# A change to a kernel

A Trainium2 kernel in Tile. Each change is traced through the code before it is run; then its result is given, and at the end why.

## The inputs

From the reference program:

~~~python
D_MODEL = 2048
BATCH = 1
SEQ = 1024
DEPTH = 1
D_MIX = D_MODEL
RWKV_W = D_MIX // 2
HGRN_W = D_MIX - RWKV_W
RWKV_HEAD = 64
RWKV_HEADS = RWKV_W // RWKV_HEAD
HGRN_EXPAND = 128
HGRN_HEADS = HGRN_W // HGRN_EXPAND
HGRN_DV = HGRN_W // HGRN_HEADS
DECAY_LORA = 96
A_LORA = 96
CHUNK = 64
NORM_EPS = 1e-6
LNX_EPS = 64e-5
N_RWKV_COLS = 4 * RWKV_W + DECAY_LORA + A_LORA
N_HGRN_COLS = 4 * HGRN_W
N_IN = N_RWKV_COLS + N_HGRN_COLS
kernel_name = "hymba_rwkv7_hgrn2_layer"
_first_inputs = setup_inputs
_narrow_inputs = setup_inputs
_drawn_inputs = setup_inputs
def setup_inputs(seed: int = 0) -> dict:
    key = jax.random.key(seed)
    ks = jax.random.split(key, 20)
    f32 = jnp.float32
    nrm = lambda k, s, sc: (jax.random.normal(k, s, f32) * sc)
    return {
        "x": nrm(ks[0], (BATCH, SEQ, D_MODEL), 1.0),
        "norm_g": 1.0 + nrm(ks[1], (DEPTH, D_MODEL), 0.02),
        "w_in": nrm(ks[2], (DEPTH, D_MODEL, N_IN), D_MODEL ** -0.5),
        "mu": jax.random.uniform(ks[3], (DEPTH, N_RWKV_COLS), f32, 0.0, 1.0),
        "w0": jax.random.uniform(ks[4], (DEPTH, RWKV_W), f32, -4.0, 0.0),
        "w2": nrm(ks[5], (DEPTH, DECAY_LORA, RWKV_W), 0.1),
        "a0": nrm(ks[6], (DEPTH, RWKV_W), 0.1),
        "a2": nrm(ks[7], (DEPTH, A_LORA, RWKV_W), 0.1),
        "k_k": 0.85 + nrm(ks[8], (DEPTH, RWKV_W), 0.02),
        "k_a": 1.0 + nrm(ks[9], (DEPTH, RWKV_W), 0.02),
        "r_k": nrm(ks[10], (DEPTH, RWKV_HEADS, RWKV_HEAD), 0.1),
        "lnx_w": 1.0 + nrm(ks[11], (DEPTH, RWKV_W), 0.02),
        "lnx_b": nrm(ks[12], (DEPTH, RWKV_W), 0.01),
        "hgrn_norm_g": 1.0 + nrm(ks[13], (DEPTH, HGRN_W), 0.02),
        "lb_param": nrm(ks[14], (DEPTH + 1, HGRN_W), 0.1),
        "w_out": nrm(ks[15], (DEPTH, D_MIX, D_MODEL), D_MIX ** -0.5),
        "final_g": 1.0 + nrm(ks[16], (D_MODEL,), 0.02),
    }
def setup_inputs(seed=0):
    import zlib
    import numpy as np
    out = dict(_first_inputs(seed))
    spreads = {}
    factors = {'a0': 4.554,
     'k_k': 8.0,
     'k_a': 8.0,
     'lnx_w': 8.0,
     'lnx_b': 8.0,
     'hgrn_norm_g': 7.459,
     'final_g': 2.899}
    for name, (base, spread) in spreads.items():
        noise = np.random.default_rng([zlib.crc32(name.encode()), seed]).standard_normal(out[name].shape)
        drawn = base * np.exp(spread * noise) if base else spread * noise
        out[name] = __import__('jax').numpy.asarray(drawn.astype(out[name].dtype))
    for name, factor in factors.items():
        out[name] = (out[name] * factor).astype(out[name].dtype)
    return out
def setup_inputs(seed=0):
    out = dict(_narrow_inputs(seed))
    wider = {'k_k': 11.39,
     'k_a': 3.76,
     'lnx_w': 5.09,
     'lnx_b': 10.34,
     'hgrn_norm_g': 4.25,
     'final_g': 3.26}
    for name, times in wider.items():
        mean = out[name].mean()
        out[name] = (mean + times * (out[name] - mean)).astype(out[name].dtype)
    return out
def setup_inputs(seed=0):
    import zlib
    import numpy as np
    out = dict(_drawn_inputs(seed))
    spreads = {}
    factors = {}
    for name, (base, spread) in spreads.items():
        noise = np.random.default_rng([zlib.crc32(name.encode()), seed]).standard_normal(out[name].shape)
        drawn = base * np.exp(spread * noise) if base else spread * noise
        out[name] = __import__('jax').numpy.asarray(drawn.astype(out[name].dtype))
    for name, factor in factors.items():
        out[name] = (out[name] * factor).astype(out[name].dtype)
    return out
~~~

## The kernel

This version passes the check below. Parts that the changes do not touch are left out, as marked.

~~~python
# ... lines 1 to 4 stand in the diff
import concourse.tile as tile
from concourse import mybir
F32 = mybir.dt.float32
F32R = mybir.dt.float32r
U8 = mybir.dt.uint8
AF = mybir.ActivationFunctionType
ALU = mybir.AluOpType
AX = mybir.AxisListType
P = 128
T = 1024
D = 2048
W = 1024
HT = 512
NK = D // P
NP = 8
LORA = 96
KS = 8
# ... lines 22 to 30 left out
CID, CBU, CPB, CPK, CBO, CO2, CRS, CIQ, NCST = 0, 128, 256, 512, 768, 896, 898, 1410, 1666
LEVELS = (1, 2, 4, 8, 16, 32)
def shape_constants():
# ... lines 34 to 36 left out
    hs, ss = (p // 32) % 2, 32 * (p // 64) + p % 32
    c[:, CBU : CBU + P] = hs[:, None] == (p // 64)[None, :]
    t = np.arange(64)
    for base, s in ((CPB, ss), (CPK, p % 64)):
        le = s[:, None] <= t[None, :]
        lt = s[:, None] < t[None, :]
        c[:, base : base + 256] = np.concatenate([le, lt, lt, le], axis=1)
    c[:, CBO : CBO + P] = (p // 64)[:, None] == (p // 64)[None, :]
    c[:, CO2 : CO2 + 2] = (p // 64)[:, None] == np.arange(2)[None, :]
    c[:, CRS : CRS + HT] = (np.arange(HT) % 64 != 0)[None, :]
# ... lines 47 to 53 stand in the diff
        lo = 2 * b * (u // b)
        m[:, P + 64 * l : P + 64 * (l + 1)] = (p[:, None] >= lo) & (p[:, None] < lo + b)
    return c, m
# ... lines 57 to 62 stand in the diff
    def constants(self, cst, msk, vecs):
        nc, cp = self.nc, self.cp
        self.cst = cp.tile([P, CIQ], F32, name="cst")
        self.csrc = cst
        self.msk = cp.tile([P, P + 64 * len(LEVELS)], U8, name="msk")
# ... lines 68 to 74 stand in the diff
        v = self.vec
        self.omu = cp.tile([P, 34], F32, name="omu")
        nc.vector.tensor_scalar(self.omu[:, 0:32], v[:, VMU : VMU + 32], -1.0, 1.0, op0=ALU.mult, op1=ALU.add)
        nc.vector.tensor_scalar(self.omu[:, 32:34], v[:, VMWD : VMWD + 2], -1.0, 1.0, op0=ALU.mult, op1=ALU.add)
        self.hw0 = cp.tile([P, NP], F32, name="hw0")
        self.ha0 = cp.tile([P, NP], F32, name="ha0")
        self.hka = cp.tile([P, NP], F32, name="hka")
        self.oka = cp.tile([P, NP], F32, name="oka")
        self.hhn = cp.tile([P, NP], F32, name="hhn")
        for dst, off in ((self.hw0, VW0), (self.ha0, VA0), (self.hka, VKA), (self.hhn, VHN)):
# ... lines 85 to 95 left out
        lb = cp.tile([P, NP], F32, name="lb")
        nc.vector.tensor_tensor(lb, e[:, 0, :], mx, op=ALU.mult)
        self.fm = cp.tile([P, NP], F32, name="fm")
        self.fc = cp.tile([P, NP], F32, name="fc")
        nc.vector.tensor_scalar(self.fm, lb, -0.5, 0.5, op0=ALU.mult, op1=ALU.add)
        nc.vector.tensor_tensor(self.fc, lb, self.fm, op=ALU.add)
    def scan_state(self, ctx):
# ... lines 103 to 110 stand in the diff
        self.Bb = sp.tile([P, 8, P], F32, name="Bb")
        self.Kb = sp.tile([P, 8, P], F32, name="Kb")
        self.Vt = sp.tile([P, 8, P], F32, name="Vt")
# ... lines 114 to 120 stand in the diff
        return self.ps.tile([P, 512], F32, name=tag, tag=tag, bufs=bufs)
    def pg(self):
        return self.psum("g", 2)
    def pm(self):
        return self.psum("m", 3)
    def pc(self):
# ... lines 127 to 135 stand in the diff
            nc.gpsimd.tensor_copy(self.carry[:rows, col : col + 1], s[:rows, HT : HT + 1])
        else:
            nc.gpsimd.tensor_copy(s[:rows, 0:1], self.carry[:rows, col : col + 1])
        nc.vector.scalar_tensor_tensor(
            dst, ps[:rows, :], self.omu[:rows, col : col + 1], s[:rows, 0:HT], op0=ALU.mult, op1=ALU.add
        )
# ... lines 142 to 148 stand in the diff
            nc.scalar.activation(th, t, AF.Tanh, scale=0.5)
            nc.vector.scalar_tensor_tensor(t, th, 1.0, t, op0=ALU.add, op1=ALU.mult)
        return t
    def hgrn_evac(self, which, i, ps):
        nc = self.nc
        if which == 0:
            th = self.tmp("th", 2)
            nc.scalar.activation(th, ps, AF.Tanh, scale=0.5)
            f = self.tmp("hf")
            nc.vector.tensor_scalar(
                f, th, self.fm[:, i : i + 1], self.fc[:, i : i + 1], op0=ALU.mult, op1=ALU.add
            )
            k = self.tmp("hk")
            nc.vector.tensor_scalar(k, f, -1.0, 1.0, op0=ALU.mult, op1=ALU.add)
            return f, k
        if which == 1:
            q = self.sp.tile([P, 4, 192], F32, name="hq", tag="hq")
            nc.scalar.copy(q[:, :, 0:P], ps.rearrange("p (c t) -> p c t", c=4))
            return q
        if which == 2:
            v = self.tmp("hv")
            nc.scalar.copy(v, ps)
            return v
        th = self.tmp("th", 2)
        nc.scalar.activation(th, ps, AF.Tanh, scale=0.5)
        g = self.tmp("hg")
        nc.vector.scalar_tensor_tensor(g, th, 1.0, ps, op0=ALU.add, op1=ALU.mult)
        return g
    def hgrn_scan(self, i, half, f, k, q, v, g, y):
        nc, ident = self.nc, self.ident
        nch = 4
        cs = [slice(c * P, (c + 1) * P) for c in range(nch)]
        pt = self.pm()
        for c in range(nch):
            nc.tensor.transpose(pt[:, cs[c]], v[:, cs[c]], ident)
        vt = self.tmp("hvt")
        nc.scalar.copy(vt, pt)
        qp = self.tmp("hqp")
        nc.vector.tensor_tensor(
# ... lines 188 to 195 stand in the diff
            plv = pl[:, 0:384].rearrange("p (c n) -> p c n", c=2)
            for c in (0, 1):
                nc.tensor.matmul(plv[:, c, :], lhsT=k[:, cs[c0 + c]], rhs=q[:, c0 + c, :], start=True, stop=True)
            nc.vector.copy_predicated(
                AT[:, c0 : c0 + 2, :], self.msk[:, 0:P].unsqueeze(1).broadcast_to([P, 2, P]), plv[:, :, 0:P]
            )
            nc.vector.copy_predicated(
                AT[:, c0 : c0 + 2, :].rearrange("p c (u e) -> p c u e", e=2)[:, :, :, 1],
# ... lines 204 to 208 left out
        for l in range(1, 8):
# ... lines 210 to 215 left out
            nc.vector.tensor_tensor(
                kv[:, :, 0, :], kv[:, :, 0, :], tv[:, :, 1:2].broadcast_to([P, n, h]), op=ALU.mult
            )
            nc.vector.tensor_tensor(
                qv[:, :, 1, :], qv[:, :, 1, :], tv[:, :, 0:1].broadcast_to([P, n, h]), op=ALU.mult
            )
# ... lines 222 to 229 stand in the diff
            rows = P if b < 64 else 64
            for c in range(nch):
                nc.tensor.matmul(
                    pl[:rows, c * 64 : (c + 1) * 64],
                    lhsT=k[:, c * P : c * P + rows],
# ... lines 235 to 248 left out
        pk = self.pm()
        for c in range(nch):
            nc.tensor.transpose(pk[:, cs[c]], k[:, cs[c]], ident)
        kt = self.tmp("hkt", tag="hq")
        nc.scalar.copy(kt, pk)
        yield
        yield
# ... lines 256 to 265 stand in the diff
            )
        yield
        yield
        po = self.pm()
# ... lines 270 to 276 stand in the diff
            nc.scalar.activation(sq[:, cs[c]], po[:, cs[c]], AF.Square, accum_out=ss[:, c : c + 1])
        nc.gpsimd.tensor_scalar(ss[:, 0:nch], ss[:, 0:nch], 1.0 / P, NORM_EPS, op0=ALU.mult, op1=ALU.add)
        nc.gpsimd.tensor_tensor(ss[:, 4 : 4 + nch], ss[:, 0:nch], self.mhalf[:, 0:nch], op=ALU.pow)
        yield
# ... lines 281 to 283 left out
        on = self.tmp("on", tag="hv")
        for c in range(nch):
            nc.scalar.activation(on[:, cs[c]], po[:, cs[c]], AF.Copy, scale=ss[:, 4 + c : 5 + c])
        yield
        yield
        pt = self.pm()
        for c in range(nch):
# ... lines 291 to 297 stand in the diff
        col = slice(i * P, (i + 1) * P)
# ... lines 299 to 306 stand in the diff
        nc.scalar.activation(ksq, kk, AF.Square)
        yield
        yield
        yield
        pz = self.pm()
        nc.tensor.matmul(pz, lhsT=wa[:, 0, :], rhs=thwd, start=True, stop=True)
        thw = self.tmp("th", 2)
        nc.scalar.activation(thw, pz, AF.Tanh, scale=0.5, bias=one(self.hw0))
# ... lines 315 to 319 left out
        nc.scalar.activation(Em, G, AF.Exp, scale=0.5 * C0)
# ... lines 321 to 324 left out
        nc.scalar.activation(tha, pz, AF.Tanh, scale=0.5, bias=one(self.ha0))
# ... lines 326 to 352 left out
        nc.vector.scalar_tensor_tensor(ab, tha, 1.0, kk, op0=ALU.add, op1=ALU.mult)
        yield
        for h in (0, 1):
            hp = slice(64 * h, 64 * h + 64)
            nc.vector.tensor_tensor(
                Bb.rearrange("p c (b h t) -> p c b h t", b=2, h=2)[hp, :, :, h, :],
                ab.rearrange("p (c b t) -> p c b t", b=2, t=32)[hp],
                Em.rearrange("p (c b t) -> p c b t", b=2, t=32)[hp],
                op=ALU.mult,
            )
            yield
        nc.vector.tensor_tensor(AR[:, :, 0:4:3, :], par(r), Ev[:, :, :, 1:65], op=ALU.mult)
# ... lines 365 to 370 stand in the diff
            for c in range(4 * q, 4 * q + 4):
                nc.tensor.matmul(
                    pp[:, (c % 4) * P : (c % 4 + 1) * P], lhsT=Bb[:, c, :],
                    rhs=AR[:, c // 2, 2 * (c % 2) : 2 * (c % 2) + 2, :], start=True, stop=True,
                )
            for c in range(4 * q, 4 * q + 4):
                nc.vector.scalar_tensor_tensor(
                    PB[:, c, :], pp[:, (c % 4) * P : (c % 4 + 1) * P], D2[:, c : c + 1],
# ... lines 379 to 397 stand in the diff
            yield
        for q in (0, 1):
            pt = self.pm()
            for c in range(4 * q, 4 * q + 4):
                nc.tensor.transpose(pt[0:64, (c % 4) * P : (c % 4 + 1) * P], v[:, 64 * c : 64 * c + 64], ident)
            for h in (0, 1):
                nc.scalar.copy(
                    Vt[64 * h : 64 * h + 64, 4 * q : 4 * q + 4, 64 * h : 64 * h + 64],
# ... lines 406 to 440 left out
        for q in (0, 1):
            pt = self.pm()
# ... lines 443 to 447 left out
        for t in range(1, 32):
            w = sp.tile([P, 8, 32], F32, name="Xw")
            nc.vector.tensor_tensor(
                w[:, :, 0 : t + 1], X[:, :, 0 : t + 1],
                L[:, 0 : t + 1, t].unsqueeze(1).broadcast_to([P, 8, t + 1]), op=ALU.mult,
            )
            nc.vector.tensor_reduce(X[:, :, t : t + 1], w[:, :, 0 : t + 1], axis=AX.X, op=ALU.add)
# ... lines 455 to 478 stand in the diff
            for c in range(4 * q, 4 * q + 4):
                nc.tensor.transpose(pt[:, (c % 4) * P : (c % 4 + 1) * P], Bb[:, c, :], ident)
            for c in range(4 * q, 4 * q + 4):
                nc.scalar.activation(
                    Bt[:, c, :], pt[:, (c % 4) * P : (c % 4 + 1) * P], AF.Copy, scale=D2[:, c : c + 1]
# ... lines 484 to 486 left out
        for _ in range(XWAIT):
# ... lines 488 to 502 left out
        for c in range(8):
            nc.tensor.matmul(
                p2[0:32, 64 * c : 64 * c + 64], lhsT=Y1[:, c, :], rhs=self.Xh[:, c, :], start=True, stop=True
            )
        for e in (0, 1):
            nc.scalar.copy(
                TT[64 * (1 - e) : 64 * (1 - e) + 32, e::2, 64:P],
                p2[0:32, :].rearrange("p (j e t) -> p j e t", e=2, t=64)[:, :, e, :],
# ... lines 511 to 517 stand in the diff
            wc = Ep[:, c, 64:65]
            ps = self.pc()
            nc.tensor.matmul(ps[:, 0:P], lhsT=PK[:, c, :], rhs=Vt[:, c, :], start=True, stop=False)
            nc.tensor.matmul(ps[:, 0:P], lhsT=AR[:, c // 2, 2 * e : 2 * e + 2, :], rhs=S, start=False, stop=True)
            R = sp.tile([P, P], F32, name="R", bufs=2)
            nc.vector.tensor_copy(R, ps[:, 0:P])
            SW = sp.tile([P, P], F32, name="SW", bufs=2)
            nc.scalar.activation(SW, S, AF.Copy, scale=wc)
            yield
            pu = self.pc()
            nc.tensor.matmul(pu[:, 0:P], lhsT=TT[:, c, :], rhs=R, start=True, stop=True)
            U = sp.tile([P, P], F32, name="U", bufs=2)
            nc.vector.tensor_tensor(U, pu[:, 0:P], cst[:, CBU : CBU + P], op=ALU.mult)
            pq = self.pc()
            nc.tensor.matmul(pq[:, 0:P], lhsT=Kt[:, c, :], rhs=Vt[:, c, :], start=True, stop=False)
            yield
            nc.tensor.matmul(pq[:, 0:P], lhsT=Bt[:, c, :], rhs=U, start=False, stop=True)
            nc.vector.scalar_tensor_tensor(S, pq[:, 0:P], wc, SW, op0=ALU.mult, op1=ALU.add)
# ... lines 536 to 541 stand in the diff
        nc.gpsimd.tensor_scalar_mul(st[:, 0, :], st[:, 0, :], 1.0 / 64)
        yield
        yield
        nc.vector.tensor_tensor(Yg, Yg, st[:, 0, :].unsqueeze(2).broadcast_to([P, 8, 64]), op=ALU.subtract)
        sq = self.tmp("th", 2)
        nc.scalar.activation(sq, Y.rearrange("p j n -> p (j n)"), AF.Square)
# ... lines 548 to 555 left out
        nc.vector.tensor_tensor(Yg, Yg, st[:, 2, :].unsqueeze(2).broadcast_to([P, 8, 64]), op=ALU.mult)
        yield
        yield
        pt = self.pm()
        for j in range(4):
            nc.tensor.transpose(pt[:, j * P : (j + 1) * P], Y[:, j, :], ident)
# ... lines 562 to 568 stand in the diff
        nc.vector.tensor_tensor(lo, src, hi.bitcast(F32), op=ALU.subtract)
    def weights(self, blocks):
        self.blocks, self.block, self.edge = blocks, 0, 0
        self.raws, self.parts = [], []
    def feed(self, part):
        nc, wp = self.nc, self.wp
        per, end = NK // KH, len(self.blocks) * (NK // KH)
        ahead = min(part + DAHEAD, max(part, self.edge) + SAHEAD - 1, end)
        while len(self.raws) * (KS // KH) < ahead:
            w, col, n = self.blocks[len(self.raws) // (NK // KS)]
            kb = len(self.raws) % (NK // KS)
            raw = wp.tile([P, KS, P], F32, name="raw", bufs=RAWB)
            nc.sync.dma_start(
                out=raw[:, :, 0:n],
                in_=w[kb * KS * P : (kb + 1) * KS * P, col : col + n].rearrange("(k p) c -> p k c", p=P),
            )
            self.raws.append(raw)
        while len(self.parts) < min(part + SAHEAD, end):
            m = len(self.parts)
            n = self.blocks[m // per][2]
            raw = self.raws[m // (KS // KH)]
            k0 = (m % (KS // KH)) * KH
            hi = wp.tile([P, KH, P], F32R, name="whi", bufs=WB)
# ... lines 592 to 598 stand in the diff
        for m in range(NK // KH):
            part = self.block * (NK // KH) + m
            self.feed(part)
            hi, lo = self.parts[part]
            for k in range(KH):
                kk = m * KH + k
                x = xs[kk]
                nc.tensor.matmul(ps[0:n, :], lhsT=hi[:, k, 0:n], rhs=x[:, 0, :], start=kk == 0, stop=False)
                nc.tensor.matmul(ps[0:n, :], lhsT=hi[:, k, 0:n], rhs=x[:, 1, :], start=False, stop=False)
                nc.tensor.matmul(ps[0:n, :], lhsT=lo[:, k, 0:n], rhs=x[:, 0, :], start=False, stop=kk == NK - 1)
# ... lines 609 to 615 stand in the diff
        self.evac = lambda: evac(ps)
    def step(self):
        for lane in list(self.scans):
            todo = self.scans[lane]
            if next(todo[0], self) is self:
                todo.pop(0)
# ... lines 622 to 628 stand in the diff
        nc.gpsimd.tensor_tensor(ss, ss, self.mhalf[:, 0:n], op=ALU.pow)
# ... lines 630 to 725 stand in the diff
        ctx.enter_context(tc.manual_schedule())
# ... lines 727 to 747 stand in the diff
                    L.shifted(lora["w"], ps, 32, L.vec[:, VMWD : VMWD + 1], half, LORA)
                    nc.scalar.activation(lora["w"], lora["w"], AF.Tanh)
# ... lines 750 to 803 stand in the diff
        b = np.asarray(b).reshape(-1)
        if b.size == LORA:
            b = np.concatenate([b, np.zeros(P - LORA, b.dtype)])
        cols.append(b.reshape(-1, P).T)
    return np.ascontiguousarray(np.concatenate(cols, axis=1))
def kernel(x, norm_g, w_in, mu, w0, w2, a0, a2, k_k, k_a, r_k, lnx_w, lnx_b, hgrn_norm_g, lb_param, w_out, final_g):
    import concourse.bacc as bacc
# ... lines 811 to 815 left out
    cst, msk = shape_constants()
# ... lines 817 to 830 left out
    aps = [nc.dram_tensor(f"in_{n}", a.shape, mybir.dt.from_np(a.dtype), kind="ExternalInput").ap() for n, a in ins.items()]
    aps.append(nc.dram_tensor("out", (T, D), F32, kind="ExternalOutput").ap())
# ... lines 833 to 836 left out
~~~

## The check

Each version is built for the chip and then run in the instruction-level simulator with its race detector on. The run must end, and the outputs must be finite and agree with the reference within bounds. A version can fail by a data race, a semaphore race, a deadlock, NaN or inf, wrong values, a read of memory that it has not written, or a refusal by the build. The simulator fills memory that was never written with NaN and refuses most reads of bytes that still belong to an earlier tile. Tile gives a tile its slot at its first write; tiles of one tag take their slots in the order in which the code first writes them, while other ready work may be reordered; a deadlock over slots is found when the kernel is built.

## Change 1, to the kernel above

~~~diff
--- before.py
+++ after.py
@@ -1,4 +1,5 @@
 import math
+from functools import partial
 from contextlib import ExitStack
 import numpy as np
 import concourse.bass as bass
@@ -47,7 +48,7 @@
     q = p // 32
     iq = np.arange(8)[None, :, None] + 8 * q[:, None, None] == np.arange(32)[None, None, :]
     c[:, CIQ : CIQ + 256] = iq.reshape(P, 256)
-    m = np.zeros((P, P + 64 * len(LEVELS)), np.uint8)
+    m = np.zeros((P, P + 64 * len(LEVELS)), np.float32)
     m[:, :P] = np.eye(P)
     u = np.arange(64)
     for l, b in enumerate(LEVELS):
@@ -57,6 +58,7 @@
 class Layer:
     def __init__(self, ctx, tc):
         self.tc, self.nc = tc, tc.nc
+        self.sq = getattr(self.nc, "gpsimd")
         self.cp = ctx.enter_context(tc.tile_pool(name="const", bufs=1))
         self.ps = ctx.enter_context(tc.tile_pool(name="ps", bufs=1, space=bass.MemoryType.PSUM))
         self.dr = ctx.enter_context(tc.tile_pool(name="dr", bufs=1, space=bass.MemoryType.DRAM))
@@ -68,7 +70,7 @@
         self.vec = cp.tile([P, NVEC], F32, name="vec")
         nc.sync.dma_start(out=self.vec, in_=vecs)
         nc.sync.dma_start(out=self.cst, in_=cst[:, 0:CIQ])
-        nc.sync.dma_start(out=self.msk, in_=msk)
+        self.msrc = msk
         self.ident = self.cst[:, CID : CID + P]
         self.mhalf = cp.tile([P, 8], F32, name="mhalf")
         nc.vector.memset(self.mhalf, -0.5)
@@ -103,8 +105,11 @@
         nc = self.nc
         self.sp = ctx.enter_context(self.tc.tile_pool(name="scan", bufs=1))
         sp = self.sp
-        self.S = sp.tile([P, NP, P], F32, name="S")
-        self.HS = sp.tile([P, NP, P], F32, name="HS")
+        mf = sp.tile([P, P + 64 * len(LEVELS)], F32, name="mf", tag="PB")
+        nc.sync.dma_start(out=mf, in_=self.msrc)
+        nc.gpsimd.tensor_copy(self.msk, mf)
+        self.rstate = [self.dr.tile([P, P], F32, name=f"rstate{i}") for i in range(NP)]
+        self.hstate = [self.dr.tile([P, P], F32, name=f"hstate{i}") for i in range(NP)]
         self.carry = sp.tile([P, 34], F32, name="carry")
         self.AT = sp.tile([P, 4, P], F32, name="AT")
         self.Ep = sp.tile([P, 8, 65], F32, name="Ep")
@@ -114,7 +119,7 @@
         self.TT = sp.tile([P, 8, P], F32, name="TT")
         self.Pb = sp.tile([64, 8, 64], F32, name="Pb")
         self.Xh = sp.tile([64, 8, 64], F32, name="Xh")
-        for t in (self.S, self.HS, self.AT, self.Bb, self.Kb, self.Vt, self.TT, self.Pb, self.Xh):
+        for t in (self.AT, self.Bb, self.Kb, self.Vt, self.TT, self.Pb, self.Xh):
             nc.gpsimd.memset(t, 0.0)
         nc.gpsimd.memset(self.Ep[:, :, 0:1], 1.0)
     def psum(self, tag, bufs):
@@ -127,9 +132,11 @@
         return self.psum("c", 3)
     def tmp(self, name, bufs=1, n=HT, parts=P, tag=None):
         return self.sp.tile([parts, n], F32, name=name, tag=tag or name, bufs=bufs)
+    def col_tile(self, name):
+        return self.ap.tile([P, HT + 1], F32, name=name, tag="a", bufs=AB)
     def shifted(self, dst, ps, col, mu, half, rows=P):
         nc = self.nc
-        s = self.tmp("shift", 2, HT + 1)
+        s = self.col_tile("shift")
         nc.scalar.activation(s[:rows, 1:], ps[:rows, :], AF.Copy, scale=mu[:rows])
         if half == 0:
             nc.gpsimd.memset(s[:rows, 0:1], 0.0)
@@ -142,7 +149,7 @@
     def rwkv_evac(self, which, i, half, ps):
         nc = self.nc
         mu = self.vec[:, VMU + 8 * which + i : VMU + 8 * which + i + 1]
-        t = self.tmp(("r_", "k_", "v_", "g_")[which], (1, 1, 1, 2)[which])
+        t = self.col_tile(("r_", "k_", "v_", "g_")[which])[:, 0:HT]
         self.shifted(t, ps, 8 * which + i, mu, half)
         if which == 3:
             th = self.tmp("th", 2)
@@ -188,8 +195,8 @@
             qp.rearrange("p (c t) -> p c t", c=nch), q[:, :, 0:P], f.rearrange("p (c t) -> p c t", c=nch), op=ALU.mult
         )
         nc.scalar.copy(q[:, :, P:192], qp.rearrange("p (c u e) -> p c u e", c=nch, e=2)[:, :, :, 1])
-        yield
-        yield
+        for _ in range(HW0):
+            yield
         AT = self.AT
         for c0 in (0, 2):
             pl = self.pm()
@@ -222,8 +229,8 @@
             nt = self.sp.tile([P, n], F32, name=f"tot{b}")
             nc.vector.tensor_tensor(nt, tv[:, :, 0], tv[:, :, 1], op=ALU.mult)
             tot = nt
-            yield
-            yield
+            for _ in range(HW1):
+                yield
             if b == P:
                 break
             pl = self.pm()
@@ -256,10 +263,12 @@
         psu = self.pm()
         for c in range(nch):
             nc.tensor.matmul(psu[:, cs[c]], lhsT=kt[:, cs[c]], rhs=vt[:, cs[c]], start=True, stop=True)
-        st = self.sp.tile([P, 3, P], F32, name="hst")
-        S0 = self.HS[:, i, :]
-        s3 = self.sp.tile([P, P], F32, name="hs3")
-        states = [S0, st[:, 0, :], st[:, 1, :], st[:, 2, :], s3]
+        st = self.sp.tile([P, 5, P], F32, name="hst")
+        states = [st[:, c, :] for c in range(5)]
+        if half == 0:
+            nc.gpsimd.memset(states[0], 0.0)
+        else:
+            self.sq.dma_start(out=states[0], in_=self.hstate[i])
         for c in range(nch):
             nc.vector.scalar_tensor_tensor(
                 states[c + 1], states[c], tot[:, c : c + 1], psu[:, cs[c]], op0=ALU.mult, op1=ALU.add
@@ -270,7 +279,8 @@
         for c in range(nch):
             nc.tensor.matmul(po[:, cs[c]], lhsT=AT[:, c, :], rhs=vt[:, cs[c]], start=True, stop=False)
             nc.tensor.matmul(po[:, cs[c]], lhsT=qp[:, cs[c]], rhs=states[c], start=False, stop=True)
-        nc.gpsimd.tensor_copy(S0, s3)
+        if half == 0:
+            self.sq.dma_start(out=self.hstate[i], in_=states[4])
         ss = self.tmp("hss", 1, 8)
         sq = self.tmp("th", 2)
         for c in range(nch):
@@ -291,7 +301,7 @@
             nc.tensor.transpose(pt[:, cs[c]], on[:, cs[c]], ident)
         yt = self.tmp("yt", tag="hf")
         nc.vector.scalar_tensor_tensor(yt, pt, self.hhn[:, i : i + 1], g, op0=ALU.mult, op1=ALU.mult)
-        nc.sync.dma_start(out=y, in_=yt)
+        self.sq.dma_start(out=y, in_=yt)
     def rwkv_scan(self, i, half, r, k, v, g, thwd, adm, w2, a2, lsc, xsc, y):
         nc, sp, ident, cst = self.nc, self.sp, self.ident, self.cst
         Ep, Bb, Kb, Vt, TT = self.Ep, self.Bb, self.Kb, self.Vt, self.TT
@@ -299,8 +309,13 @@
         one = lambda tile_, off=0: tile_[:, off + i : off + i + 1]
         ch = lambda x: x.rearrange("p (c t) -> p c t", t=64)
         wa = sp.tile([LORA, 2, P], F32, name="wa")
-        nc.sync.dma_start(out=wa[:, 0, :], in_=w2[:, col])
-        nc.sync.dma_start(out=wa[:, 1, :], in_=a2[:, col])
+        self.sq.dma_start(out=wa[:, 0, :], in_=w2[:, col])
+        self.sq.dma_start(out=wa[:, 1, :], in_=a2[:, col])
+        S = sp.tile([P, P], F32, name="S", bufs=2)
+        if half == 0:
+            nc.gpsimd.memset(S, 0.0)
+        else:
+            self.sq.dma_start(out=S, in_=self.rstate[i])
         kk = self.tmp("kk")
         nc.scalar.activation(kk, k, AF.Copy, scale=one(self.vec, VKK))
         ksq = self.tmp("ksq")
@@ -365,6 +380,8 @@
         yield
         PB = sp.tile([P, 8, P], F32, name="PB")
         PBv = PB.rearrange("p (j e) t -> p j (e t)", e=2)
+        for _ in range(PW):
+            yield
         for q in (0, 1):
             yield
             pp = self.pm()
@@ -379,19 +396,19 @@
                     cst[:, CPB + (c % 2) * P : CPB + (c % 2 + 1) * P], op0=ALU.mult, op1=ALU.mult,
                 )
         yield
+        q_ = self.sq
         for b in (0, 1):
             for h in (0, 1):
                 rows = slice(64 * b + 32 * h, 64 * b + 32 * h + 32)
-                for e in (0, 1):
-                    nc.sync.dma_start(
-                        out=lsc[b, e::2, h, :, :].rearrange("j s t -> s j t"),
-                        in_=PBv[rows, :, 64 + 64 * e + 32 * b : 96 + 64 * e + 32 * b],
-                    )
+                q_.dma_start(
+                    out=lsc[b, :, h, :, :].rearrange("(j e) s t -> s j e t", e=2),
+                    in_=PBv[rows, :, 64:192].rearrange("s j (e u) -> s j e u", e=2)[:, :, :, 32 * b : 32 * b + 32],
+                )
         L = sp.tile([P, 32, 32], F32, name="L")
         for q in range(4):
-            nc.sync.dma_start(out=L[32 * q : 32 * q + 32], in_=lsc.rearrange("b c h s t -> (b c h) s t"))
+            q_.dma_start(out=L[32 * q : 32 * q + 32], in_=lsc.rearrange("b c h s t -> (b c h) s t"))
         X = sp.tile([P, 8, 32], F32, name="X")
-        nc.sync.dma_start(out=X.rearrange("p j t -> p (j t)"), in_=self.csrc[:, CIQ : CIQ + 256])
+        self.sq.dma_start(out=X.rearrange("p j t -> p (j t)"), in_=self.csrc[:, CIQ : CIQ + 256])
         for h in (0, 1):
             hp = slice(64 * h, 64 * h + 64)
             nc.vector.tensor_tensor(Kb[hp, :, 64 * h : 64 * h + 64], ch(km)[hp], ch(Em)[hp], op=ALU.mult)
@@ -455,24 +472,24 @@
             if t % SUB == SUB - 1:
                 yield
         for q in range(4):
-            nc.sync.dma_start(
+            q_.dma_start(
                 out=xsc.rearrange("b c h s t -> (b c h) s t")[:, 8 * q : 8 * q + 8, :], in_=X[32 * q : 32 * q + 32]
             )
         Xl = sp.tile([64, 8, 32], F32, name="Xl", tag="X")
         for h in (0, 1):
-            nc.sync.dma_start(out=Xl[32 * h : 32 * h + 32], in_=xsc[0, :, h].rearrange("c s t -> s c t"))
-            nc.sync.dma_start(
+            q_.dma_start(out=Xl[32 * h : 32 * h + 32], in_=xsc[0, :, h].rearrange("c s t -> s c t"))
+        for h in (0, 1):
+            q_.dma_start(
                 out=self.Xh[32 * h : 32 * h + 32, :, 32 * h : 32 * h + 32],
                 in_=xsc[1, :, h].rearrange("c s t -> s c t"),
             )
         for b in (0, 1):
             for e in (0, 1):
                 ab0 = 64 * (1 - e) + 32 * b
-                for h in (0, 1):
-                    nc.sync.dma_start(
-                        out=TT[ab0 : ab0 + 32, e::2, 64 * b + 32 * h : 64 * b + 32 * h + 32],
-                        in_=xsc[b, e::2, h].rearrange("c s t -> s c t"),
-                    )
+                q_.dma_start(
+                    out=TT[ab0 : ab0 + 32, e::2, 64 * b : 64 * b + 64].rearrange("s j (h t) -> s j h t", h=2),
+                    in_=xsc[b, e::2].rearrange("j h s t -> s j h t"),
+                )
         Bt = sp.tile([P, 8, P], F32, name="Bt", tag="L")
         for q in (0, 1):
             pt = self.pm()
@@ -511,7 +528,6 @@
             )
         yield
         Y = sp.tile([P, 4, P], F32, name="Y", tag="kk")
-        S = self.S[:, i, :]
         for c in range(8):
             e = c % 2
             yr = slice(64 * e, 64 * e + 64)
@@ -536,6 +552,8 @@
             nc.tensor.matmul(ps[:, P : 2 * P], lhsT=PB[:, c, :], rhs=U, start=True, stop=True)
             nc.vector.tensor_tensor(Y[yr, c // 2, :], ps[yr, P : 2 * P], R[yr, :], op=ALU.add)
             yield
+        if half == 0:
+            self.sq.dma_start(out=self.rstate[i], in_=S)
         Yg = Y.rearrange("p j (h n) -> p (j h) n", h=2)
         st = self.sp.tile([P, 3, 8], F32, name="gn")
         nc.vector.tensor_reduce(st[:, 0, :].unsqueeze(2), Yg, axis=AX.X, op=ALU.add)
@@ -562,7 +580,7 @@
         yt = self.tmp("yt", tag="ksq")
         nc.vector.scalar_tensor_tensor(yt, pt, one(self.vec, VLW), bv, op0=ALU.mult, op1=ALU.add)
         nc.vector.scalar_tensor_tensor(yt, yt, 0.5, g, op0=ALU.mult, op1=ALU.mult)
-        nc.sync.dma_start(out=y, in_=yt)
+        self.sq.dma_start(out=y, in_=yt)
     def split(self, hi, lo, src):
         nc = self.nc
         nc.scalar.copy(hi, src)
@@ -592,7 +610,7 @@
             lo = wp.tile([P, KH, P], F32R, name="wlo", bufs=WB)
             self.split(hi[:, :, 0:n], lo[:, :, 0:n], raw[:, k0 : k0 + KH, 0:n])
             self.parts.append((hi, lo))
-    def gemm(self, xs, evac):
+    def gemm(self, xs, evac, refill=None):
         nc = self.nc
         n = self.blocks[self.block][2]
         ps = self.pg()
@@ -609,7 +627,11 @@
                 if kk == EVAC and self.evac:
                     self.evac()
                     self.evac = None
+                if refill and kk:
+                    next(refill)
                 self.step()
+        if refill:
+            next(refill)
         self.block += 1
         if self.evac:
             self.evac()
@@ -622,7 +644,16 @@
                 if not todo:
                     del self.scans[lane]
     def queue(self, lane, scan):
-        self.scans.setdefault(lane, []).append(scan)
+        where = self.held if self.hold and lane == "out" else self.scans
+        where.setdefault(lane, []).append(scan)
+    def release(self):
+        for lane, todo in self.held.items():
+            self.scans.setdefault(lane, []).extend(todo)
+        self.held = {}
+    def flush(self):
+        if self.evac:
+            self.evac()
+        self.evac = None
     def rstd(self, ss, n, count):
         nc = self.nc
         nc.gpsimd.tensor_scalar(ss, ss, 1.0 / count, NORM_EPS, op0=ALU.mult, op1=ALU.add)
@@ -630,96 +661,150 @@
     def x_slots(self):
         return [self.xp.tile([P, 2, HT], F32R, name="xs", tag="xs", bufs=NK) for _ in range(NK)]
     def prep(self, x, ng, half):
-        nc, wp = self.nc, self.wp
+        nc, tc = self.nc, self.tc
         xv = x[half * HT : (half + 1) * HT, :].rearrange("(a p) d -> p a d", p=P)
-        ss = self.cp.tile([P, 2, 4], F32, name="xss", bufs=2)
-        for a in range(4):
-            for b in range(2):
-                xr = wp.tile([P, KS * P], F32, name="raw", tag="raw", bufs=RAWB)
-                nc.sync.dma_start(out=xr, in_=xv[:, a, b * KS * P : (b + 1) * KS * P])
-                nc.scalar.activation(xr, xr, AF.Square, accum_out=ss[:, b, a : a + 1])
-                self.step()
-        rs = self.cp.tile([P, 4], F32, name="xrs", bufs=2)
-        nc.gpsimd.tensor_tensor(rs, ss[:, 0, :], ss[:, 1, :], op=ALU.add)
-        self.rstd(rs, 4, D)
+        ss = self.cp.tile([P, 4, 2], F32, name="xss")
+        rs = self.cp.tile([P, 4], F32, name="xrs")
         xs = self.x_slots()
-        for k2 in range(NK // 2):
-            xr = wp.tile([P, 4, 2 * P], F32, name="raw", tag="raw", bufs=RAWB)
-            nc.sync.dma_start(out=xr, in_=xv[:, :, k2 * 2 * P : (k2 + 1) * 2 * P])
-            nc.vector.tensor_tensor(xr, xr, rs.unsqueeze(2).broadcast_to([P, 4, 2 * P]), op=ALU.mult)
-            for j in range(2):
-                k = 2 * k2 + j
+        with tc.tile_pool(name="x", bufs=1) as xp:
+            xr = xp.tile([P, 4, D], F32, name="xr")
+            sq = xp.tile([P, 2, D // 2], F32, name="sq")
+            for a in range(4):
+                for b in range(2):
+                    nc.sync.dma_start(
+                        out=xr[:, a, b * D // 2 : (b + 1) * D // 2], in_=xv[:, a, b * D // 2 : (b + 1) * D // 2]
+                    )
+            for a in range(4):
+                nc.scalar.activation(sq[:, 0, :], xr[:, a, 0 : D // 2], AF.Square, accum_out=ss[:, a, 0:1])
+                xb = xr[:, a, D // 2 :]
+                nc.vector.scalar_tensor_tensor(
+                    sq[:, 1, :], xb, 1.0, xb, op0=ALU.mult, op1=ALU.mult, accum_out=ss[:, a, 1:2]
+                )
+                nc.gpsimd.tensor_tensor(rs[:, a : a + 1], ss[:, a, 0:1], ss[:, a, 1:2], op=ALU.add)
+                self.rstd(rs[:, a : a + 1], 1, D)
+            for a in range(4):
+                if a % 2:
+                    nc.scalar.activation(xr[:, a, :], xr[:, a, :], AF.Copy, scale=rs[:, a : a + 1])
+                else:
+                    nc.vector.tensor_scalar_mul(xr[:, a, :], xr[:, a, :], rs[:, a : a + 1])
+            for k in range(NK):
                 pt = self.pm()
                 for a in range(4):
-                    nc.tensor.transpose(pt[:, a * P : (a + 1) * P], xr[:, a, j * P : (j + 1) * P], self.ident)
+                    nc.tensor.transpose(pt[:, a * P : (a + 1) * P], xr[:, a, k * P : (k + 1) * P], self.ident)
                 g = ng[:, k : k + 1]
                 nc.scalar.activation(xs[k][:, 0, :], pt, AF.Copy, scale=g)
                 nc.vector.scalar_tensor_tensor(
                     xs[k][:, 1, :], pt, g, xs[k][:, 0, :].bitcast(F32), op0=ALU.mult, op1=ALU.subtract
                 )
-                self.step()
+                if k % KH == 0:
+                    self.feed(k // KH)
         return xs
-    def mixed(self, ysc, half):
-        nc, wp = self.nc, self.wp
-        xs = self.x_slots()
-        for k2 in range(NK // 2):
-            yr = wp.tile([P, 2, HT], F32, name="raw", tag="raw", bufs=RAWB)
-            nc.sync.dma_start(
-                out=yr, in_=ysc[2 * k2 : 2 * k2 + 2, :, half * HT : (half + 1) * HT].rearrange("k p t -> p k t")
-            )
-            for j in range(2):
-                self.split(xs[2 * k2 + j][:, 0, :], xs[2 * k2 + j][:, 1, :], yr[:, j, :])
-        return xs
-    def out_evac(self, op, h, ss, fg, j, ps):
+    def prep_ahead(self, x, ng, half, dst):
         nc = self.nc
-        ot = op.tile([P, HT], F32, name="ot", bufs=2)
-        nc.scalar.copy(ot, ps)
-        def rest():
+        xv = x[half * HT : (half + 1) * HT, :].rearrange("(a p) d -> p a d", p=P)
+        ss = self.cp.tile([P, 4, 4], F32, name="xsa")
+        for a in range(4):
+            for b in range(4):
+                xr = self.col_tile("xr")[:, 0:HT]
+                nc.sync.dma_start(out=xr, in_=xv[:, a, b * HT : (b + 1) * HT])
+                for _ in range(LW):
+                    yield
+                nc.scalar.activation(xr, xr, AF.Square, accum_out=ss[:, b, a : a + 1])
+                yield
+        rs = self.cp.tile([P, 4], F32, name="xra")
+        nc.vector.tensor_reduce(rs.unsqueeze(2), ss.rearrange("p b a -> p a b"), axis=AX.X, op=ALU.add)
+        self.rstd(rs, 4, D)
+        for k in range(NK):
+            xr = self.col_tile("xr")[:, 0:HT].rearrange("p (a d) -> p a d", a=4)
+            nc.sync.dma_start(out=xr, in_=xv[:, :, k * P : (k + 1) * P])
+            for _ in range(LW):
+                yield
+            nc.vector.tensor_tensor(xr, xr, rs.unsqueeze(2).broadcast_to([P, 4, P]), op=ALU.mult)
             yield
             yield
             pt = self.pm()
             for a in range(4):
-                nc.tensor.transpose(pt[:, a * P : (a + 1) * P], ot[:, a * P : (a + 1) * P], self.ident)
-            hv = h[:, :, j * P : (j + 1) * P]
-            nc.vector.tensor_tensor(hv, hv, pt.rearrange("p (a c) -> p a c", a=4), op=ALU.add)
-            if j % 4 == 3:
+                nc.tensor.transpose(pt[:, a * P : (a + 1) * P], xr[:, a, :], self.ident)
+            xt = self.tmp("th", 2)
+            nc.scalar.activation(xt, pt, AF.Copy, scale=ng[:, k : k + 1])
+            self.sq.dma_start(out=dst[k], in_=xt)
+            yield
+    def refill(self, src, xs):
+        nc, wp = self.nc, self.wp
+        got = []
+        for k in range(NK):
+            while len(got) < min(k + YB, NK):
+                t = wp.tile([P, HT], F32, name="yr", bufs=YB)
+                nc.sync.dma_start(out=t, in_=src[len(got)])
+                got.append(t)
+            x = self.xp.tile([P, 2, HT], F32R, name="xs", tag="xs", bufs=NK)
+            self.split(x[:, 0, :], x[:, 1, :], got[k])
+            xs.append(x)
+            yield
+    def out_evac(self, j, ps):
+        nc = self.nc
+        ot = self.col_tile("ot")[:, 0:HT]
+        nc.scalar.copy(ot, ps)
+        self.queue("out", self.out_rows(j, ot))
+    def out_rows(self, j, ot):
+        nc, h, ss, fg = self.nc, self.h, self.hss, self.fg
+        for _ in range(OW):
+            yield
+        pt = self.pm()
+        for a in range(4):
+            nc.tensor.transpose(pt[:, a * P : (a + 1) * P], ot[:, a * P : (a + 1) * P], self.ident)
+        hv = h[:, :, j * P : (j + 1) * P]
+        nc.vector.tensor_tensor(hv, hv, pt.rearrange("p (a c) -> p a c", a=4), op=ALU.add)
+        if j % 4 == 3:
+            yield
+            for a in range(4):
+                sq = self.op.tile([P, HT], F32, name="sq", bufs=2)
+                hc = h[:, a, (j - 3) * P : (j + 1) * P]
+                nc.scalar.activation(sq, hc, AF.Square, accum_out=ss[:, j // 4, a : a + 1])
+                nc.vector.tensor_tensor(hc, hc, fg[:, (j - 3) * P : (j + 1) * P], op=ALU.mult)
                 yield
-                for a in range(4):
-                    sq = op.tile([P, HT], F32, name="sq", bufs=2)
-                    hc = h[:, a, (j - 3) * P : (j + 1) * P]
-                    nc.scalar.activation(sq, hc, AF.Square, accum_out=ss[:, j // 4, a : a + 1])
-                    nc.vector.tensor_tensor(hc, hc, fg[:, (j - 3) * P : (j + 1) * P], op=ALU.mult)
-                    yield
-        self.queue("out", rest())
-    def out_proj(self, op, x, xs, fg, out, half):
-        nc = self.nc
-        rows = slice(half * HT, (half + 1) * HT)
-        h = op.tile([P, 4, D], F32, name="h")
-        nc.sync.dma_start(out=h, in_=x[rows, :].rearrange("(a p) d -> p a d", p=P))
-        ss = op.tile([P, 4, 4], F32, name="hss")
-        for j in range(NK):
-            self.gemm(xs, lambda ps, j=j: self.out_evac(op, h, ss, fg, j, ps))
-        def finish():
-            rs = op.tile([P, 4], F32, name="hrs")
-            nc.vector.tensor_reduce(rs.unsqueeze(2), ss.rearrange("p j a -> p a j"), axis=AX.X, op=ALU.add)
-            self.rstd(rs, 4, D)
-            yield
-            for a in range(4):
-                if a % 2:
-                    nc.scalar.activation(h[:, a, :], h[:, a, :], AF.Copy, scale=rs[:, a : a + 1])
-                else:
-                    nc.vector.tensor_scalar_mul(h[:, a, :], h[:, a, :], rs[:, a : a + 1])
-                nc.sync.dma_start(out=out[rows, :][a * P : (a + 1) * P, :], in_=h[:, a, :])
-                yield
-        self.after = finish()
+    def out_start(self, x, half):
+        nc, op = self.nc, self.op
+        self.h = op.tile([P, 4, D], F32, name="h", bufs=2)
+        for j in range(4):
+            cols = slice(j * HT, (j + 1) * HT)
+            nc.sync.dma_start(
+                out=self.h[:, :, cols],
+                in_=x[half * HT : (half + 1) * HT, cols].rearrange("(a p) d -> p a d", p=P),
+            )
+            yield
+        self.hss = op.tile([P, 4, 4], F32, name="oss", bufs=2)
+    def out_finish(self, out, half):
+        nc, h, ss = self.nc, self.h, self.hss
+        yield
+        rs = self.op.tile([P, 4], F32, name="hrs")
+        nc.vector.tensor_reduce(rs.unsqueeze(2), ss.rearrange("p j a -> p a j"), axis=AX.X, op=ALU.add)
+        self.rstd(rs, 4, D)
+        yield
+        for a in range(4):
+            if a % 2:
+                nc.scalar.activation(h[:, a, :], h[:, a, :], AF.Copy, scale=rs[:, a : a + 1])
+            else:
+                nc.vector.tensor_scalar_mul(h[:, a, :], h[:, a, :], rs[:, a : a + 1])
+            nc.sync.dma_start(out=out[half * HT + a * P : half * HT + (a + 1) * P, :], in_=h[:, a, :])
+            yield
 RAWB = 3
 WB = 4
 KH = 4
 DAHEAD = 8
-SAHEAD = 4
+SAHEAD = 3
 EVAC = 1
 SUB = 1
 XWAIT = 8
+HW0 = 6
+PW = 3
+OW = 3
+LW = 6
+HW1 = 2
+AB = 7
+YB = 3
+OPEN = 4
+AHEAD = 3
 def layer_kernel(tc, x, w_in, w2, a2, w_out, final_g, ng, vecs, cst, msk, out):
     nc = tc.nc
     with ExitStack() as ctx:
@@ -727,21 +812,23 @@
         L = Layer(ctx, tc)
         L.xp = ctx.enter_context(tc.tile_pool(name="xs", bufs=1))
         L.wp = ctx.enter_context(tc.tile_pool(name="w", bufs=1))
-        L.scans, L.evac = {}, None
+        L.scans, L.held, L.hold, L.evac = {}, {}, False, None
         ngt = L.cp.tile([P, NK], F32, name="ngt")
         nc.sync.dma_start(out=ngt, in_=ng)
         L.constants(cst, msk, vecs)
-        ysc = L.dr.tile([NK, P, T], F32, name="ysc")
+        ysc = [[L.dr.tile([P, HT], F32, name=f"y{h}_{j}") for j in range(NK)] for h in (0, 1)]
+        xsc = [L.dr.tile([P, HT], F32, name=f"x1_{k}") for k in range(NK)]
         half_blocks = [(w_in, WD0, LORA), (w_in, AD0, LORA)]
         for i in range(NP):
             half_blocks += [(w_in, o + i * P, P) for o in (K0, R0, V0, G0, HF0, HQ0, HI0, HG0)]
         L.weights(2 * half_blocks + 2 * [(w_out, j * P, P) for j in range(NK)])
+        L.ap = ctx.enter_context(tc.tile_pool(name="cols", bufs=1))
+        L.edge = len(L.blocks) * (NK // KH)
+        xs = L.prep(x, ngt, 0)
         with ExitStack() as sctx:
             L.scan_state(sctx)
             for half in (0, 1):
-                xs = L.prep(x, ngt, half)
-                L.edge = (half + 1) * len(half_blocks) * (NK // KH)
-                cols = slice(half * HT, (half + 1) * HT)
+                nxt = []
                 lora = {}
                 def wd(ps):
                     lora["w"] = L.tmp("thwd", 1, HT, LORA)
@@ -750,54 +837,56 @@
                 def ad(ps):
                     lora["a"] = L.tmp("adm", 1, HT, LORA)
                     L.shifted(lora["a"], ps, 33, L.vec[:, VMAD : VMAD + 1], half, LORA)
+                def rwkv(ps, which, i, half, got):
+                    got[which] = L.rwkv_evac(which, i, half, ps)
+                    if which == 3:
+                        lsc = L.dr.tile([2, 8, 2, 32, 32], F32, name="lsc", bufs=2)
+                        inv = L.dr.tile([2, 8, 2, 32, 32], F32, name="inv", bufs=2)
+                        args = (got[0], got[1], got[2], got[3], lora["w"], lora["a"], w2, a2, lsc, inv)
+                        L.queue("rwkv", L.rwkv_scan(i, half, *args, ysc[half][i]))
+                def hgrn(ps, which, i, half, got):
+                    got[which] = L.hgrn_evac(which, i, ps)
+                    if which == 3:
+                        args = (*got[0], got[1], got[2], got[3])
+                        L.queue("hgrn", L.hgrn_scan(i, half, *args, ysc[half][NP + i]))
                 L.gemm(xs, wd)
                 L.gemm(xs, ad)
                 for i in range(NP):
+                    if half == 0 and i == AHEAD:
+                        L.queue("prep", L.prep_ahead(x, ngt, 1, xsc))
                     got = {}
-                    def rwkv(ps, which, i=i, got=got):
-                        got[which] = L.rwkv_evac(which, i, half, ps)
-                        if which == 3:
-                            lsc = L.dr.tile([2, 8, 2, 32, 32], F32, name="lsc", bufs=2)
-                            xsc = L.dr.tile([2, 8, 2, 32, 32], F32, name="xsc", bufs=2)
-                            L.queue(
-                                "rwkv",
-                                L.rwkv_scan(
-                                    i, half, got[0], got[1], got[2], got[3], lora["w"], lora["a"],
-                                    w2, a2, lsc, xsc, ysc[i, :, cols],
-                                ),
-                            )
                     for which in (1, 0, 2, 3):
-                        L.gemm(xs, lambda ps, which=which, rwkv=rwkv: rwkv(ps, which))
-                    hgot = {}
-                    def hgrn(ps, which, i=i, got=hgot):
-                        got[which] = L.hgrn_evac(which, i, ps)
-                        if which == 3:
-                            L.queue(
-                                "hgrn",
-                                L.hgrn_scan(i, half, *got[0], got[1], got[2], got[3], ysc[NP + i, :, cols]),
-                            )
+                        L.gemm(xs, partial(rwkv, which=which, i=i, half=half, got=got))
+                    got = {}
                     for which in (0, 1, 2, 3):
-                        L.gemm(xs, lambda ps, which=which, hgrn=hgrn: hgrn(ps, which))
-                L.evac()
-                L.evac = None
-            xs = L.mixed(ysc, 0)
-            L.edge += NK * (NK // KH)
+                        last = i == NP - 1 and which == 3
+                        L.gemm(
+                            xs, partial(hgrn, which=which, i=i, half=half, got=got),
+                            L.refill(xsc if half == 0 else ysc[0], nxt) if last else None,
+                        )
+                xs = nxt
+            for j in range(OPEN):
+                L.hold = True
+                L.gemm(xs, partial(L.out_evac, j))
             while L.scans:
                 L.step()
-        with tc.tile_pool(name="op", bufs=1) as op:
-            fg = op.tile([P, D], F32, name="fg")
-            nc.sync.dma_start(out=fg, in_=final_g.partition_broadcast(P))
-            for half in (0, 1):
-                if half:
-                    xs = L.mixed(ysc, half)
-                    L.edge += NK * (NK // KH)
-                L.out_proj(op, x, xs, fg, out, half)
-                L.evac()
-                L.evac = None
-                while L.scans:
-                    L.step()
-                for _ in L.after:
-                    pass
+            L.hold = False
+        L.op = ctx.enter_context(tc.tile_pool(name="op", bufs=1))
+        L.fg = L.op.tile([P, D], F32, name="fg")
+        nc.sync.dma_start(out=L.fg, in_=final_g.partition_broadcast(P))
+        for half in (0, 1):
+            L.queue("out", L.out_start(x, half))
+            L.release()
+            nxt = []
+            for j in range(OPEN if half == 0 else 0, NK):
+                last = half == 0 and j == NK - 1
+                L.gemm(xs, partial(L.out_evac, j), L.refill(ysc[1], nxt) if last else None)
+            xs = nxt
+            L.flush()
+            L.queue("out", L.out_finish(out, half))
+            L.evac = None
+        while L.scans:
+            L.step()
 def pack(blocks):
     cols = []
     for b in blocks:
~~~

### Trace

1. Hunks in order.
- `partial` is imported; `m` becomes float32; `self.sq` is gpsimd.
- `msk` is loaded in `scan_state` through `mf` (tag "PB") and cast by `nc.gpsimd.tensor_copy`.
- `S` and `HS` leave SBUF. DRAM tiles `rstate{i}` and `hstate{i}` carry the state; `S` becomes a two-slot tile and `hst` grows to five planes.
- `shift`, `r_`, `k_`, `v_`, `g_`, `xr` and `ot` share tag "a", AB=7.
- Yield counts become HW0, HW1 and PW; many DMAs move to gpsimd; the `lsc` and `TT` DMAs are merged to four dims.
- `gemm` takes `refill`; `queue` gets a hold; `release` and `flush` are new.
- `prep` runs once in its own pool and calls `feed`; `prep_ahead` prepares half 1 through DRAM.
- The output phase is split into OPEN=4 held gemms and the rest. SAHEAD goes from 4 to 3.

2. Mask. `mf` is [128, 128+64*6] = 512 columns, 2048 bytes, inside the 4096-byte "PB" slot. The sync DMA writes all of it, gpsimd casts 0/1 into U8 in SBUF, and PB's first write then waits for that read. `prep` before it uses only `self.ident` and `self.mhalf`, which `constants` sets up. First read of `msk`: `copy_predicated` in `hgrn_scan`, after the cast. Closed.

3. State. Half 0: `nc.gpsimd.memset(states[0], 0.0)`, four updates fill planes 1 to 4, then `self.sq.dma_start(out=self.hstate[i], in_=states[4])`. Half 1 loads plane 0 from the same tile. For rwkv, `S` is memset or loaded before the chunk loop, and stored after the eighth chunk under `half == 0`. Each DRAM tile is written once before it is read, and Tile orders the two DMAs by semaphore; queue order alone would not do, as the Trainium skill's DMA page warns. Closed by the half tests and the tile dependency.

4. Tag "a", run by hand. Per `i` the first writes are s,k,s,r,s,v,s,g. `rwkv_scan` i is queued at the second step of hgrn gemm 0; k of i+1 is written about 80 steps later, g about 128 later. At that g the live tiles are at most g(i), k, r, v, shift and g(i+1), six. `prep_ahead` holds one `xr`, which makes at most seven, exactly AB. The old separate tags already forced k, r and v of i to be dead by then, apart from the lengthening by PW=3. During OPEN: ot0, ot1 and ot2 are held, at 80, 96 and 112 steps; with g, r, k and v of i=7 that is at most seven. Some scan yields are left out; the printed ones come to about 83, leaving room below 128.

5. `refill`. `if refill and kk: next(refill)` runs for kk=1..15 and once after the loop: 16 calls for NK=16. At kk=1 it writes a new xs for old xs[0], last read at kk=0; at kk=8, old xs[7]; the last call comes after kk=15. Old `xs` and `nxt` are different lists. The source `xsc[k]` is emitted by `prep_ahead`: 16*7 + 16*9 = 256 yields from i=3, against nearly 640 steps before the last gemm. `ysc[0]` is emitted before the last gemm of half 1. `ysc[1]` is complete after `while L.scans`. Sound.

6. Closures. `rwkv` receives i, half and got by `partial`. The hgrn evac of i=7, half 0 runs in the `wd` gemm of half 1 with half=0 bound. `wd` and `ad` are evacuated within their own half. The new `thwd` is written about 80 steps after scan 7 was queued, and that scan reads it after its first few yields. No stale name.

7. Prefeed in `prep`. `if k % KH == 0: self.feed(k // KH)` gives feed(0), (1), (2), (3). `while len(self.parts) < min(part + SAHEAD, end)` makes parts 0-2, then 3, 4, 5. `whi` and `wlo` have WB=4 slots. Part 4, emitted after k=8, needs the slot of part 0, whose readers are matmuls of the first gemm. Does this close a cycle? If scalar kept strict code order, `nc.scalar.copy(hi, src)` of part 4 would block the activation of k=9. Transposes 9, 10 and 11 would fill the three "m" slots, and transpose 12 would keep the PE from the gemm: a deadlock.

8. That order against the stated rule. Only tiles of one tag keep code order in their first writes; other ready work may be reordered. The activation of k=9 does not depend on part 4, nor do later evacuations, whose "xs" and "m" slots are other tags. So xs[9..15] can complete, gemm 0 reads parts 0-3, and parts 4 and 5 then get slots. The remaining doubt is `tc.manual_schedule()`, whose effect is not printed; if it fixes engine order, step 7 is fatal. The six raws that feed(3) asks for against RAWB=3 wait on sync only, as the fourth raw of feed(0) did before.

9. Merged DMAs. For `lsc` the source is [32 partitions, 4, 2, 32] with j step 256, e step 64 and unit t; the destination is the same shape. Partition stays in dim 0, as the skill's DMA page requires. For e=0, u=32b the columns are 64+32b, for e=1 128+32b: those of the removed loop. `TT` is written 64 columns wide with h major, matching columns 64b+32h. The values agree. The Trainium skill does not give a dim limit for a plain DMA; gpsimd is an allowed issuer, nothing casts.

10. `prep_ahead` and th. `xt` is written and sent in one block, so one transient beside a long-lived `tha` fits in two slots. `accum_out` of phase one fills all 16 entries of `ss` before the reduce. In `prep`, both columns of `ss` are written before the add. The squares sum to the row norm in both forms. Values hold.

11. Output. `queue("out", out_start)` comes before `release()`, so `self.h` and `self.hss` exist before row 0 reads them. ot3 is evacuated in gemm 4 after `hold` is False, behind rows 0-2. `flush` queues row 15 before `out_finish`, and half 1's `out_start` follows `out_finish` in the lane, which took its names at its first step. `self.hss` is set after the fourth yield, still before any row. `h` has two slots.

12. Space. Scan side: -8192 (S, HS), -14344 (shift, r, k, v, g), -512 (hs3), +1024 (hst), +1024 (S), +14364 (cols), +6144 (yr): about 500 bytes less. The op phase is near 201,000 bytes of about 212,800. Fits.

13. Weighing. No wrong value, race or unwritten read was found. The riskiest new access is the write of `whi` part 4 in `prep`; it closes only through the freedom to reorder ready work. The four-dim DMAs are a smaller risk of refusal. The forecast is a pass, with deadlock at build as the main alternative.

Verdict before the run: it passes the check (chance of passing: 57 in 100).

### Result

The version deadlocked.

~~~text
DeadlockException: Deadlock detected!
Tile raw_334 (needed by I-335, InstDMACopy from kernel.py::599) is waiting for a slot of tag 'raw' (without tag= or offset=, a tile's tag is its name) of pool 'w' (bufs=3); all of that tag's slots are held by raw_224, raw_226, raw_268.
Tile whi_302 (needed by I-304, InstTensorCopy from kernel.py::586) is waiting for a slot of tag 'whi' (without tag= or offset=, a tile's tag is its name) of pool 'w' (bufs=4); all of that tag's slots are held by whi_228, whi_232, whi_236, whi_270.
Tile m_327 (needed by I-328, InstMatmult from kernel.py::693) is waiting for a slot of tag 'm' (without tag= or offset=, a tile's tag is its name) of pool 'ps' (bufs=3); all of that tag's slots are held by m_306, m_313, m_320.
If the tiles on a line above must be live at the same time, raise bufs= for their tag or give some of them another tag.
  line 922, in kernel: with tile.TileContext(nc) as tc:
~~~

## Trying a fix

Step 7 found this cycle: `whi_302` is part 4, blocked because parts 0 to 3 hold all four `whi` slots, and `m_306`, `m_313`, `m_320` are transposes 9 to 11. `raw_334` is downstream. A repair can keep `prep` within `WB` parts; later ones can wait for the first gemm.

~~~diff
--- before.py
+++ after.py
@@ -697,5 +697,5 @@
                     xs[k][:, 1, :], pt, g, xs[k][:, 0, :].bitcast(F32), op0=ALU.mult, op1=ALU.subtract
                 )
-                if k % KH == 0:
+                if k % KH == 0 and k // KH + SAHEAD <= WB:
                     self.feed(k // KH)
         return xs
~~~

`prep` now calls only feed(0) and feed(1), which make parts 0 to 3 for four slots. Part 4 comes in feed(2) of the first gemm, after the matmuls on part 0, and raw 5 waits only for part 3. No tile or byte is added. The remaining risks were hidden by the early deadlock: the count of seven in tag "a" and the four-dimensional DMAs. A pass is more likely than not. Chance of passing: 77 in 100.

The patched version was refused by the build.

~~~text
ValueError: Unable to balance aps with more than 3 dims for APs lsc_846 and PB_947 with shapes [32, 8, 1, 32] and [32, 4, 2, 32]; aps [[32, 32], [2048, 8], [1, 1], [1, 32]] and [[1024, 32], [256, 4], [64, 2], [1, 32]]
  Generated at kernel.py:403
  line 922, in kernel: with tile.TileContext(nc) as tc:
~~~

### A second try, on top of the first

The slot deadlock no longer appears; the build now stops at a refusal that step 13 weighed as a risk. The message pairs `lsc_846` with `PB_947`. On the `PB` side, j steps 256 and e steps 64, so rows, j, e and t stay four dims, and the merged `lsc` copy exceeds the three that can be balanced. The merged `TT` copy has the same slip: its SBUF side folds h and t into 64 columns, but `xsc[b, e::2]` steps 32, 4096, 1024 and 1 for s, j, h and t, and none fold. A repair must give each copy at most three dims. Looping over e for `lsc` and over h for `TT` does so, on the gpsimd queue that the change chose, with the bytes unchanged.

~~~diff
--- before.py
+++ after.py
@@ -401,8 +401,9 @@
             for h in (0, 1):
                 rows = slice(64 * b + 32 * h, 64 * b + 32 * h + 32)
-                q_.dma_start(
-                    out=lsc[b, :, h, :, :].rearrange("(j e) s t -> s j e t", e=2),
-                    in_=PBv[rows, :, 64:192].rearrange("s j (e u) -> s j e u", e=2)[:, :, :, 32 * b : 32 * b + 32],
-                )
+                for e in (0, 1):
+                    q_.dma_start(
+                        out=lsc[b, e::2, h, :, :].rearrange("j s t -> s j t"),
+                        in_=PBv[rows, :, 64 + 64 * e + 32 * b : 96 + 64 * e + 32 * b],
+                    )
         L = sp.tile([P, 32, 32], F32, name="L")
         for q in range(4):
@@ -487,8 +488,9 @@
             for e in (0, 1):
                 ab0 = 64 * (1 - e) + 32 * b
-                q_.dma_start(
-                    out=TT[ab0 : ab0 + 32, e::2, 64 * b : 64 * b + 64].rearrange("s j (h t) -> s j h t", h=2),
-                    in_=xsc[b, e::2].rearrange("j h s t -> s j h t"),
-                )
+                for h in (0, 1):
+                    q_.dma_start(
+                        out=TT[ab0 : ab0 + 32, e::2, 64 * b + 32 * h : 64 * b + 32 * h + 32],
+                        in_=xsc[b, e::2, h].rearrange("c s t -> s c t"),
+                    )
         Bt = sp.tile([P, 8, P], F32, name="Bt", tag="L")
         for q in (0, 1):
~~~

Both copies return to the three-dim forms that the kernel used before the change, so neither can meet this refusal; the other new DMAs printed have at most three dims. The price is eight more gpsimd DMAs per rwkv scan, each still ordered by its tiles. What stays open is the rest of the build and the run in the simulator, neither reached yet. Chance of passing: 77 in 100.

The patched version passed the check.

The run confirms both patches together on the simulator; the patched version was not run on a chip. They cure the faults. Given up are the prefetch of parts 4 and 5 in `prep` and the merged `lsc` and `TT` copies. "raw 5 waits only for part 3" fits the fifth raw, whose slot parts 2 and 3 free; `self.raws[5]` waits for parts 4 and 5. The `TT` split was not tested alone.

## Why change 1 failed

The deciding rule, which the code and the first message support: where engines keep code order, as under `tc.manual_schedule()`, a copy that waits for a tile slot must not stand, on its engine, before work that the slot's readers need. Here part 4, one beyond WB, waited for the matmuls on part 0, and the scalar activations from k=9 on stood behind its copy; they free the "m" slots for transpose 12, which stands before those matmuls on the PE. The old `prep` never called `feed`.

The second rule is the build's: after adjacent dims fold, the two sides of a DMA must balance in at most three dims. The removed loops over e for `lsc` and over h for `TT` kept to that.

On a chip. The build stops while the instructions are being ordered, so no program exists and nothing reaches a chip.

The trace in hindsight. Step 7 found the true cycle. Step 8 dropped it. Its remark that the activation of k=9 does not depend on part 4 holds for the data, but the conclusion "So xs[9..15] can complete" is false. It assumed that the scheduler would lift those evacuations over the blocked copy on the same engine. The permission "may be reordered" was treated as certainty.

The line `ctx.enter_context(tc.manual_schedule())` was named in step 8 itself as making step 7 fatal if it fixes order, then given little weight.

Step 13's "it closes only through the freedom to reorder ready work" left the cycle open, and its main forecast failed. The six-raw count of step 8 is right.

Step 9 checked columns and values of the merged copies, but did not count the dims left after folding. Step 13's smaller suspicion, a refusal of the four-dim DMAs, came true once the deadlock was gone. The patched version no longer has those DMAs.

To carry over. When a prefetch is moved ahead of its first consumer, count the tiles it requests before any consumer is issued against `bufs`. Under `manual_schedule`, do not close a resulting slot wait by assuming that later ready work on the same engine overtakes it. When DMAs are merged, fold adjacent dims on each side and count what is left against three.
